# A change to a kernel

A Trainium2 kernel in raw Bass. Each change is traced through the code before it is run; then its result is given, and at the end why.

## The inputs

From the reference program:

~~~python
D_MODEL = 1024
BATCH = 1
SEQ = 512
DEPTH = 1
HEAD_DIM = 64
ATTN_GROUPS = ((128, 1), (512, 4), (2048, 16))
HEADS_PER_GROUP = 4
N_ATTN_HEADS = HEADS_PER_GROUP * len(ATTN_GROUPS)
ATTN_WIDTH = N_ATTN_HEADS * HEAD_DIM
BLK = 128
ROPE_THETA = 10000.0
SGU_CHUNK = 128
SGU_GROUPS = 12
SGU_GROUP_DIM = 64
SGU_WIDTH = SGU_GROUPS * SGU_GROUP_DIM
IN_WIDTH = 3 * ATTN_WIDTH + 2 * SGU_WIDTH + 2 * D_MODEL
SPLITS = (ATTN_WIDTH, 2 * ATTN_WIDTH, 3 * ATTN_WIDTH, 3 * ATTN_WIDTH + 2 * SGU_WIDTH, 3 * ATTN_WIDTH + 2 * SGU_WIDTH + D_MODEL)
N_EXPERTS = 32
TOP_K = 4
D_EXPERT = D_MODEL
SWIGLU_LIMIT = 7.0
SWIGLU_ALPHA = 1.702
MOE_BLOCK = 128
EPS = 1e-6
NEG_INF = -1e30
kernel_name = "hybrid_dilated_attn_sgu_moe"
_drawn_inputs = setup_inputs
def setup_inputs(seed: int = 0) -> dict:
    key = jax.random.key(seed)
    ks = jax.random.split(key, 20)
    f32 = jnp.float32
    nrm = lambda k, shape, scale: jax.random.normal(k, shape, f32) * scale
    x = jax.random.normal(ks[0], (BATCH, SEQ, D_MODEL), f32)
    offset = jax.random.randint(ks[1], (BATCH, 1), 0, 1024, dtype=jnp.int32)
    positions = offset + jnp.arange(SEQ, dtype=jnp.int32)[None, :]
    return {
        "x": x,
        "positions": positions,
        "norm1_g": 1.0 + nrm(ks[2], (DEPTH, D_MODEL), 0.02),
        "w_in": nrm(ks[3], (DEPTH, D_MODEL, IN_WIDTH), D_MODEL ** -0.5),
        "q_norm_g": 1.0 + nrm(ks[4], (DEPTH, HEAD_DIM), 0.02),
        "k_norm_g": 1.0 + nrm(ks[5], (DEPTH, HEAD_DIM), 0.02),
        "sgu_ln_g": 1.0 + nrm(ks[6], (DEPTH, SGU_WIDTH), 0.02),
        "sgu_ln_b": nrm(ks[7], (DEPTH, SGU_WIDTH), 0.02),
        "w_spatial": nrm(ks[8], (DEPTH, SGU_GROUPS, SGU_CHUNK, SGU_CHUNK), SGU_CHUNK ** -0.5),
        "b_spatial": 1.0 + nrm(ks[9], (DEPTH, SGU_GROUPS, SGU_CHUNK), 0.1),
        "w_branch_a": nrm(ks[10], (DEPTH, ATTN_WIDTH, D_MODEL), ATTN_WIDTH ** -0.5),
        "w_branch_b": nrm(ks[11], (DEPTH, SGU_WIDTH, D_MODEL), SGU_WIDTH ** -0.5),
        "w_out": nrm(ks[12], (DEPTH, D_MODEL, D_MODEL), D_MODEL ** -0.5),
        "norm2_g": 1.0 + nrm(ks[13], (DEPTH, D_MODEL), 0.02),
        "w_router": nrm(ks[14], (DEPTH, D_MODEL, N_EXPERTS), D_MODEL ** -0.5),
        "b_router": nrm(ks[15], (DEPTH, N_EXPERTS), 0.01),
        "w_gate_up": nrm(ks[16], (DEPTH, N_EXPERTS, D_MODEL, 2 * D_EXPERT), D_MODEL ** -0.5),
        "b_gate_up": nrm(ks[17], (DEPTH, N_EXPERTS, 2 * D_EXPERT), 0.01),
        "w_down": nrm(ks[18], (DEPTH, N_EXPERTS, D_EXPERT, D_MODEL), D_EXPERT ** -0.5),
        "b_down": nrm(ks[19], (DEPTH, N_EXPERTS, D_MODEL), 0.01),
    }
def setup_inputs(seed=0):
    import zlib
    import numpy as np
    out = dict(_drawn_inputs(seed))
    spreads = {}
    factors = {'q_norm_g': 5.157, 'k_norm_g': 7.281, 'b_gate_up': 8.0, 'b_down': 8.0, 'sgu_ln_b': 3.037}
    for name, (base, spread) in spreads.items():
        noise = np.random.default_rng([zlib.crc32(name.encode()), seed]).standard_normal(out[name].shape)
        drawn = base * np.exp(spread * noise) if base else spread * noise
        out[name] = __import__('jax').numpy.asarray(drawn.astype(out[name].dtype))
    for name, factor in factors.items():
        out[name] = (out[name] * factor).astype(out[name].dtype)
    return out
~~~

## The kernel

This version passes the check below. Parts that the changes do not touch are left out, as marked.

~~~python
from contextlib import ExitStack
import numpy as np
import concourse.bass as bass
from concourse import mybir
P = 128
F32 = mybir.dt.float32
I32 = mybir.dt.int32
U32 = mybir.dt.uint32
ALU = mybir.AluOpType
# ... lines 10 to 15 stand in the diff
class Steps:
    def __init__(self, eng, sem, before=0):
        self.eng, self.sem, self.before, self.n = eng, sem, before, 0
# ... lines 19 to 22 left out
def hybrid_layer(nc, x, positions, norm1_g, w_in, q_norm_g, k_norm_g, sgu_ln_g, sgu_ln_b, w_spatial,
                 b_spatial, w_branch_a, w_branch_b, w_out, norm2_g, w_router, b_router, w_gate_up,
                 b_gate_up, w_down, b_down, out):
    _, T, D = x.shape
    TT = T // P
    KD = D // P
    HD = q_norm_g.shape[1]
    HALF = HD // 2
    AW = w_branch_a.shape[1]
# ... lines 32 to 34 left out
    HPG = HEADS // GROUPS
    GW = HPG * HD
    SG = w_spatial.shape[1]
    SW = SG * HD
    E = w_router.shape[2]
    F = w_down.shape[2]
    KF = F // P
    TOPK = 4
    CW = 256
    PAIRS = D // CW
# ... lines 45 to 48 left out
    LIMIT, ALPHA = 7.0, 1.702
    COL_V = 3 * AW + SW
    COL_U = 3 * AW
    COL_GA = 3 * AW + 2 * SW
# ... lines 53 to 58 stand in the diff
        def sem(name):
            return ctx.enter_context(nc.semaphore(name))
        SLOT = 2 * F
        ring = sb("ring", [P, RING, SLOT])
        flat = ring[:, :, :].rearrange("p s n -> p (s n)")
        qk = flat[:, 0:2 * TT * AW].rearrange("p (k t n) -> p k t n", k=2, t=TT)
        at = 2 * TT * AW
# ... lines 66 to 78 left out
        work = sb("work", [P, 20480])
        o_x, o_h, o_qk, o_a, o_s = 0, 4096, 8192, 14336, 17408
        xs = work[:, o_x:o_x + TT * D].rearrange("p (t n) -> p t n", t=TT)
        hT = work[:, o_h:o_h + KD * T].rearrange("p (k t) -> p k t", k=KD)
        qkT = work[:, o_qk:o_qk + 12 * T].rearrange("p (k t) -> p k t", k=12)
        mergedT = work[:, o_qk:o_qk + KD * T].rearrange("p (k t) -> p k t", k=KD)
# ... lines 85 to 99 stand in the diff
        act = work[:, o_h + 3 * D:o_h + 4 * D].rearrange("p (k c) -> p k c", k=KF)
        sel = work[:, o_a + TT * D:o_a + TT * D + TT * P].rearrange("p (t c) -> p t c", t=TT)
        aux_at = o_a + TT * D + TT * P
        aux = work[:, aux_at:aux_at + TT * E * 2].rearrange("p (t e a) -> p t e a", t=TT, e=E)
        hot_at = aux_at + TT * E * 2
        hot = work[:, hot_at:hot_at + TT * TOPK * E].rearrange("p (t k e) -> p t k e", t=TT, k=TOPK)
        hotg_at = hot_at + TT * TOPK * E
        hotg = work[:, hotg_at:hotg_at + TT * TOPK * E].rearrange("p (t k e) -> p t k e", t=TT, k=TOPK)
        assert hotg_at + TT * TOPK * E <= 20480
# ... lines 109 to 115 stand in the diff
        wspT = sb("wspT", [P, SG, P])
        cos_t = sb("cos_t", [P, 8, HALF])
        sin_t = sb("sin_t", [P, 8, HALF])
# ... lines 119 to 125 stand in the diff
        bsp = sb("bsp", [P, SG])
        g1 = sb("g1", [P, KD])
        pos_i = sb("pos_i", [P, 8], I32)
# ... lines 129 to 133 left out
        mstat = sb("mstat", [P, 12, HPG])
        nmstat = sb("nmstat", [P, 12, HPG])
        lstat = sb("lstat", [P, 12, HPG])
# ... lines 137 to 143 stand in the diff
        idx = sb("idx", [P, 1], U32)
        scf = sc[:, :, :].rearrange("p a n -> p (a n)")
        lg = scf[:, 0:128].rearrange("p (t e) -> p t e", t=TT)
# ... lines 147 to 154 left out
        nblk = scf[:, 544:576]
        scan = scf[:, 576:576 + 96].rearrange("p (a n) -> p a n", a=2)
# ... lines 157 to 170 stand in the diff
        s_chunk = [sem(f"chunk_loaded{s}") for s in range(4)]
        consts = sem("consts_made")
# ... lines 173 to 191 left out
        out_done, out_read = sem("out_done"), sem("out_read")
# ... lines 193 to 198 left out
        s_slot = [sem(f"slot_loaded{s}") for s in range(RING)]
        slot_used = sem("slot_used")
# ... lines 201 to 209 stand in the diff
        smalls = [
            (pos_i[:, 0:4], pos.rearrange("(j p) -> p j", p=P)),
            (pos_i[:, 4:8], pos.rearrange("(p j) -> p j", p=P)),
            (g1[:, :], norm1_g[0].rearrange("(k p) -> p k", p=P)),
            (qkg[:, 0, :], q_norm_g[0].partition_broadcast(P)),
            (qkg[:, 1, :], k_norm_g[0].partition_broadcast(P)),
# ... lines 216 to 229 stand in the diff
            return [u % 4 - 1, u % 4] if 0 < u < 4 else [u % 4]
        def unit_width(u):
# ... lines 232 to 264 left out
        def _(sp):
            for t in range(TT):
                sp.dma_start(xs[:, t, :], x[0, t * P:(t + 1) * P, :]).then_inc(s_x, 16)
            last = {}
            for n in range(CHUNKS):
                w, c, k = chunk_src(n)
                s = chunk_slot(n)
                if s in last:
                    sp.wait_ge(*chunk_used(last[s]))
                last[s] = n
                sp.dma_start(stream[s][:, 0:k * CW].rearrange("p (k n) -> p k n", k=k),
# ... lines 276 to 281 stand in the diff
                if s < KD:
                    return ring[:, s, :], gate_up[s * P:(s + 1) * P, :]
# ... lines 284 to 286 left out
            for s in range(RING):
                if s >= KD:
# ... lines 289 to 295 stand in the diff
            items = sp.value_load(meta_i[0:1, 3 * MI:3 * MI + 1], min_val=E, max_val=E + 15)
            with sp.Fori(1, items) as i:
                e = sp.value_load(meta_i[0:1, bass.ds(i, 1)], min_val=0, max_val=E - 1)
                gu = w_gate_up[0, bass.ds(e, 1)].rearrange("e k n -> (e k) n")
# ... lines 300 to 306 stand in the diff
                        sp.wait_ge(slot_used, (i - 1) * (RING - 2) + s + 1 - (s > KD - 1))
                    sp.dma_start(*slot_copy(s, gu, dn)).then_inc(s_slot[s], 16)
            sp.wait_ge(y_added, items * 16)
            sp.dma_start(out[0], y_acc[0:T, :]).then_inc(out_stored, 16)
            sp.wait_ge(out_stored, 16)
        @block.gpsimd
        def _(pool):
            step = Steps(pool, pool_step)
            pool.sem_inc(rows_free, 1)
            pool.sem_inc(merged, 1)
            step(pool.memset(ident[:, :], 0.0))
            pool.affine_select(out=ident[:, :], in_=ident[:, :], compare_op=ALU.not_equal, fill=1.0, base=0,
                               pattern=[[-1, P]], channel_multiplier=1).then_inc(consts, 1)
            step(pool.memset(ones[:, :], 1.0))
            pool.affine_select(out=upper[:, :], in_=ones[:, :], compare_op=ALU.is_gt, fill=0.0, base=0,
                               pattern=[[1, P]], channel_multiplier=-1)
# ... lines 323 to 326 left out
            pool.affine_select(out=wsp_raw, in_=wsp_raw, compare_op=ALU.is_ge, fill=0.0, base=0,
                               pattern=[[0, SG], [-1, P]], channel_multiplier=1).then_inc(consts, 1)
            step(pool.memset(band[:, :], 0.0))
            step(pool.affine_select(out=band[:, :], in_=band[:, :], compare_op=ALU.is_ge, fill=NEG, base=P,
                                    pattern=[[-1, 2 * P]], channel_multiplier=1))
            step(pool.affine_select(out=band[:, :], in_=band[:, :], compare_op=ALU.is_ge, fill=NEG, base=0,
                                    pattern=[[1, 2 * P]], channel_multiplier=-1))
            pool.iota(dist, pattern=[[-1, P]], base=T, channel_multiplier=1)
            pool.iota(iota_e[:, :], pattern=[[1, E]], base=0, channel_multiplier=0,
# ... lines 336 to 341 stand in the diff
            pool.affine_select(out=pick[:, :, :].rearrange("p i (a d) -> p i a d", a=2),
                               in_=pick[:, :, :].rearrange("p i (a d) -> p i a d", a=2),
                               compare_op=ALU.is_equal, fill=0.0, base=0,
                               pattern=[[-1, 2], [-2, 2], [0, HD]], channel_multiplier=1).then_inc(consts, 1)
            for kind in range(2):
                for t in range(TT):
                    pool.wait_ge(scaled, kind * TT + t + 1)
                    v = qk[:, kind, t, :].rearrange("p (h d) -> p h d", d=HD)
                    pool.tensor_tensor(v, v, qkg[:, kind, :].unsqueeze(1).to_broadcast([P, HEADS, HD]),
                                       ALU.mult).then_inc(gained, 1)
            for t in range(TT):
                pool.wait_ge(ln_scaled, t + 1)
                step(pool.tensor_tensor(ztok[:, t, :], ztok[:, t, :], lnb[:, 0, :], ALU.mult))
                pool.tensor_tensor(ztok[:, t, :], ztok[:, t, :], lnb[:, 1, :], ALU.add).then_inc(ln_done, 1)
            with pool.Fori(0, PAIRS) as i:
                for jj in range(2):
                    pool.wait_ge(part_b, 2 * i + jj + 1)
                    m = mergedT[:, bass.ds(2 * i + jj, 1), :].rearrange("p a t -> p (a t)")
                    pool.tensor_tensor(m, m, pt[:, jj * T:jj * T + T], ALU.add).then_inc(merged, 1)
# ... lines 361 to 376 stand in the diff
        def _(ae):
            ae.sem_inc(yrow_ready, 1)
            for dst, src in smalls:
                ae.dma_start(dst, src, allow_slow_non_contiguous=True).then_inc(s_small, 16)
# ... lines 381 to 389 left out
            for b in range(SETUP):
                ae.wait_ge(setup_t, b + 1)
                src = bank[:, 4 + b % 4, :]
# ... lines 393 to 400 left out
            ae.sem_inc(proj_read, 2)
            for kind in range(3):
                for g in range(GROUPS):
                    for t in range(TT):
                        n = kind * 12 + g * TT + t
                        ae.wait_ge(proj_done, n + 1)
                        dst = (qk[:, kind] if kind < 2 else vtok)[:, t, g * GW:(g + 1) * GW]
                        ae.copy(dst, bank[:, n % 2, 0:CW]).then_inc(proj_read, 1)
# ... lines 409 to 424 left out
            for s in range(SLOTS):
# ... lines 426 to 429 left out
                if s < 24:
                    ae.wait_ge(proj_done, 36 + s + 1)
                    c, t = divmod(s, TT)
                    dst = ztok if c < 3 else utok
# ... lines 434 to 444 left out
            for a in range(2):
                for g in range(GROUPS):
                    ae.wait_ge(ml_t, 3 * a + g + 1)
                    src, dst = bank[0:HPG, 2 + 3 * a + g, :], mlrow[:, a, g, :]
                    if g > 0:
                        dst = dst.rearrange("p (m s) -> p s m", s=4)
                        src = src.rearrange("p (s m) -> p s m", s=4)
                    ae.copy(dst, src).then_inc(ml_e, 1)
            ae.wait_ge(gexp_in, 1)
            ae.activation(wrow, wrow, ACT.Exp, scale=SCALE).then_inc(gexp, 1)
            for k in range(KA):
                ae.wait_ge(sgu_t, k + 1)
                ae.copy(sguT[:, k, :], bank[:, 2 + k, :]).then_inc(sgu_e, 1)
            ae.sem_inc(gate_read, 4)
            with ae.Fori(0, PAIRS) as i:
                for ab in range(2):
                    for jj in range(2):
# ... lines 462 to 464 left out
                        ae.activation(sc[:, ab, jj * T:jj * T + T], bank[:, 4 * jj + ab, :],
                                      ACT.Sigmoid).then_inc(gate_read, 1)
            for t in range(TT):
                ae.wait_ge(out_read, 4 * (PAIRS - 1) + t + 1)
# ... lines 469 to 472 left out
            for t in range(TT):
                ae.wait_ge(hf_t, t + 1)
                b = 2 * (t % 2)
                ae.copy(hfT[:, :, t * P:(t + 1) * P].rearrange("p (a k) c -> p a k c", a=2),
# ... lines 477 to 482 stand in the diff
                        bank[:, 6 + half, :].rearrange("p (k c) -> p k c", k=4)).then_inc(gather_read, 1)
            ae.wait_ge(meta_loaded, 1)
            items = ae.value_load(meta_i[0:1, 3 * MI:3 * MI + 1], min_val=E, max_val=E + 15)
# ... lines 486 to 506 stand in the diff
            ve.wait_ge(consts, 4)
            step(ve.tensor_scalar(dist, dist, 3, None, ALU.bitwise_and))
# ... lines 509 to 511 left out
            ve.tensor_scalar(rs[:, :], ss[:, :], 1.0 / D, EPS, ALU.mult, ALU.add).then_inc(rms_var, 1)
            ve.wait_ge(rms_root, 1)
            step(ve.reciprocal(rs[:, :], rs[:, :]))
            for t in range(TT):
                ve.tensor_scalar(xr[:, t, :], xs[:, t, :], rs[:, t:t + 1], None, ALU.mult).then_inc(xr_ready, 1)
# ... lines 517 to 522 left out
            for which, dst in ((0, trig[:, 2]), (1, trig[:, 3])):
# ... lines 524 to 526 left out
                src = ang
                for part in TWO_PI:
                    step(ve.scalar_tensor_tensor(out=dst, in0=n_t, scalar=-part, in1=src, op0=ALU.mult, op1=ALU.add))
                    src = dst
                step(ve.tensor_scalar(dst, dst, 0.5 * float(np.pi) * which, PI_IN, ALU.add, ALU.min))
                step(ve.tensor_scalar(dst, dst, -PI_IN, None, ALU.max))
            ve.sem_inc(trig_ready, 1)
            for k in range(KD):
                ve.wait_ge(hT_t, k + 1)
                ve.tensor_scalar(hT[:, k, :], bank[:, k % 4, :], g1[:, k:k + 1], None, ALU.mult).then_inc(hT_e, 1)
# ... lines 537 to 610 left out
            for g in range(SG):
                ve.wait_ge(mix_done, g + 1)
                u_g = utok[:, :, g * HD:(g + 1) * HD]
                ve.scalar_tensor_tensor(out=u_g, in0=bank[:, g % 2, 0:TT * HD].rearrange("p (t d) -> p t d", t=TT),
                                        scalar=bsp[:, g:g + 1], in1=u_g, op0=ALU.add, op1=ALU.mult).then_inc(mix_read, 1)
# ... lines 616 to 619 left out
            ve.tensor_tensor(wrow, mr, mrow.unsqueeze(1).to_broadcast([HPG, GROUPS, T]), ALU.subtract).then_inc(gexp_in, 1)
# ... lines 621 to 625 left out
            ve.tensor_tensor(wrow, wrow, drow.unsqueeze(1).to_broadcast([HPG, GROUPS, T]), ALU.mult).then_inc(wrow_ready, 1)
            for k in range(KA):
                ve.wait_ge(spread_done, k + 1)
                ve.tensor_tensor(attnT[:, k, :], attnT[:, k, :], bank[:, 2 + k, :], ALU.mult).then_inc(spread_read, 1)
            ve.sem_inc(y_read, 4)
            with ve.Fori(0, PAIRS) as i:
                for ab in range(2):
                    for jj in range(2):
# ... lines 634 to 636 left out
                        if ab == 0:
                            dst = mergedT[:, bass.ds(2 * i + jj, 1), :].rearrange("p a t -> p (a t)")
                        else:
                            dst = pt[:, jj * T:jj * T + T]
# ... lines 641 to 644 left out
                        if ab == 1:
                            ve.wait_ge(y_read, n + 1 + 4)
                            ve.sem_inc(part_b, 1)
            for c in range(PAIRS):
                for t in range(TT):
# ... lines 650 to 652 left out
                    ve.tensor_tensor(v, v, bank[:, n % 2, 0:CW], ALU.add).then_inc(out_read, 1)
            ve.wait_ge(rms2_sum, TT)
            ve.tensor_scalar(rs[:, :], ss[:, :], 1.0 / D, EPS, ALU.mult, ALU.add).then_inc(rms2_var, 1)
            ve.wait_ge(rms2_root, 1)
            step(ve.reciprocal(rs[:, :], rs[:, :]))
            ve.wait_ge(s_g2, 16)
            for t in range(TT):
                ve.scalar_tensor_tensor(out=hf[:, t, :], in0=xs[:, t, :], scalar=rs[:, t:t + 1], in1=g2b,
                                        op0=ALU.mult, op1=ALU.mult).then_inc(hf_ready, 1)
            ve.wait_ge(logit_done, 1)
            step(ve.tensor_tensor(lg, bank[:, 4, 0:TT * E].rearrange("p (t e) -> p t e", t=TT),
# ... lines 664 to 675 left out
            ve.tensor_reduce(chosen, hot.rearrange("p t k e -> p t e k"), AX_X, ALU.add).then_inc(chosen_ready, 1)
            ve.wait_ge(topexp, 1)
            step(ve.tensor_reduce(gsum, ge, AX_X, ALU.add))
            step(ve.reciprocal(gsum, gsum))
# ... lines 680 to 686 stand in the diff
            ve.tensor_scalar(posm, posm, -1.0, None, ALU.add)
            step(ve.tensor_copy(cnt, bank[:, 5, TT * E:TT * E + E]))
# ... lines 689 to 704 left out
            step(ve.scalar_tensor_tensor(out=cmpn, in0=iota_e[:, :], scalar=meta[:, 0:1], in1=cnt,
                                         op0=ALU.is_equal, op1=ALU.mult))
# ... lines 707 to 774 stand in the diff
            for b in range(SETUP):
                if b >= 4:
                    pe.wait_ge(setup_e, b - 3)
                for a in range(4):
                    dst = bank[:, 4 + b % 4, :]
# ... lines 780 to 796 left out
            pe.wait_ge(setup_e, SETUP)
# ... lines 798 to 907 left out
            pe.wait_ge(merged, 2 * PAIRS + 1)
            pe.wait_ge(gate_read, 4 + 4 * PAIRS)
            for c in range(PAIRS):
                w = stream[c].rearrange("p (k n) -> p k n", k=KD)
                pe.wait_ge(s_chunk[c], 16 * chunk_turn[15 + 4 * PAIRS + c])
                for t in range(TT):
                    n = c * TT + t
                    if n >= 2:
                        pe.wait_ge(out_read, n - 1)
# ... lines 917 to 920 left out
            pe.wait_ge(out_read, 4 * PAIRS)
# ... lines 922 to 939 left out
                              start=(s == 0), stop=(s == t))
            for s in range(TT):
# ... lines 942 to 947 stand in the diff
            ins.then_inc(metarow_done, 1)
            pe.wait_ge(meta_loaded, 1)
            items = pe.value_load(meta_i[0:1, 3 * MI:3 * MI + 1], min_val=E, max_val=E + 15)
            def by_width(cls, work_at):
                with pe.If(cls < 1):
                    work_at(WIDTHS[0])
                with pe.Else():
                    with pe.If(cls < 2):
                        work_at(WIDTHS[1])
                    with pe.Else():
                        work_at(P)
# ... lines 959 to 970 left out
            def first_gather(N):
# ... lines 972 to 1021 stand in the diff
def kernel(**inputs):
# ... lines 1023 to 1035 left out
~~~

## The check

Each version is built for the chip and then run in the instruction-level simulator with its race detector on. The run must end, and the outputs must be finite and agree with the reference within bounds. A version can fail by a data race, a semaphore race, a deadlock, NaN or inf, wrong values, a read of memory that it has not written, or a refusal by the build. The simulator fills memory that was never written with NaN and refuses most reads of bytes that still belong to an earlier tile.

## Change 1, to the kernel above

~~~diff
--- before.py
+++ after.py
@@ -10,6 +10,7 @@
 ACT = mybir.ActivationFunctionType
 AX_X = mybir.AxisListType.X
 WIDTHS = (64, 96)
+HW = WIDTHS[0]
 ROUND = 1.5 * 2.0 ** 23
 PI_IN = 3.1415925
 TWO_PI = (6.28125, 0.0019354820251464844, -1.7484556025237907e-07)
@@ -53,6 +54,7 @@
     COL_GB = COL_GA + D
     assert T == 4 * P and GW == CW and SW == AW and D == F and KD == 8
     RING = KD + KF // 2
+    BW = D // 2
     with ExitStack() as ctx:
         def sb(name, shape, dt=F32):
             return ctx.enter_context(nc.sbuf_tensor(name, shape, dt))
@@ -85,15 +87,17 @@
         g2b = work[:, o_qk + KD * T:o_qk + KD * T + D]
         attnT = work[:, o_a:o_a + KA * T].rearrange("p (k t) -> p k t", k=KA)
         sguT = work[:, o_s:o_s + KA * T].rearrange("p (k t) -> p k t", k=KA)
-        bias_raw = work[0:E, o_qk:o_qk + 3 * F]
+        bias_raw = work[0:E, o_qk:o_qk + 2 * F]
+        bdn = work[0:E, o_qk + (KD * T) + D:o_qk + (KD * T) + 2 * D]
         wsp_raw = work[:, o_a:o_a + SG * P].rearrange("p (g s) -> p g s", g=SG)
         bsp_raw = work[0:SG, o_a + SG * P:o_a + SG * P + P]
         lnb = work[:, o_s:o_s + 2 * SW].rearrange("p (a n) -> p a n", a=2)
         hf = work[:, o_a:o_a + TT * D].rearrange("p (t n) -> p t n", t=TT)
         hfT = hT
         xgT = work[:, o_qk:o_qk + KD * P].rearrange("p (k c) -> p k c", k=KD)
-        yT = work[:, o_qk + D:o_qk + 2 * D].rearrange("p (k c) -> p k c", k=KD)
-        yrow = work[:, o_qk + 2 * D:o_qk + 3 * D]
+        yrow = work[:, o_qk + D:o_qk + 2 * D]
+        gu_tok = work[:, o_qk + 2 * D:o_qk + 4 * D].rearrange("p (b n) -> p b n", b=4)
+        bsum = work[:, o_h:o_h + TT * D].rearrange("p (t n) -> p t n", t=TT)
         gate = work[:, o_h:o_h + D].rearrange("p (k c) -> p k c", k=KF)
         up = work[:, o_h + D:o_h + 2 * D].rearrange("p (k c) -> p k c", k=KF)
         sg = work[:, o_h + 2 * D:o_h + 3 * D].rearrange("p (k c) -> p k c", k=KF)
@@ -109,7 +113,7 @@
         sc = sb("sc", [P, 2, 1024])
         pt = sb("pt", [P, 1024])
         dist = pt[:, 0:P].bitcast(I32)
-        slots_iota = pt[:, 0:T]
+        slots_iota, slots_twice = pt[:, 0:T], pt[:, T:T + P]
         ident = sb("ident", [P, P])
         upper = sb("upper", [P, P])
         ones = sb("ones", [P, P])
@@ -119,7 +123,7 @@
         band = sb("band", [P, 2 * P])
         diag = sb("diag", [P, P])
         qkg = sb("qkg", [P, 2, HD])
-        biases = sb("biases", [P, 3 * KF, E])
+        biases = sb("biases", [P, 2 * KF, E])
         wr = sb("wr", [P, KD, E])
         brb = sb("brb", [P, E])
         pick = sb("pick", [HPG, 2, P])
@@ -137,7 +141,7 @@
         bn = sb("bn", [P, TT, 2, 6])
         mv = sb("mv", [P, TT, 2])
         iota_e = sb("iota_e", [P, E])
-        pcol = sb("pcol", [P, 2])
+        pcol = sb("pcol", [P, 3])
         tiny = sb("tiny", [P, 16])
         MI = 64
         meta_i = cos_t[0:1, 0:4 * MI // HALF, :].rearrange("p a c -> p (a c)").bitcast(I32)
@@ -157,14 +161,18 @@
         cmpe = scf[:, 672:704]
         cmpn = scf[:, 704:736]
         meta = scf[:, 736:740]
-        bias_now = scf[:, 768:768 + 3 * KF]
+        bias_now = scf[:, 768:768 + 2 * KF]
         aux_now = scf[:, 800:800 + 2 * TT].rearrange("p (t a) -> p t a", t=TT)
         slot_now = scf[:, 810:812]
         slot_next = scf[:, 812:814]
         slot_pad = scf[:, 814:815]
         rel = scf[:, 816:820]
+        row_f = scf[:, 820:821]
+        gates = scf[:, 1024:1024 + TT * E].rearrange("p (t e) -> p t e", t=TT)
+        gatesT = scf[0:E, 1280:1280 + T]
         bank = ctx.enter_context(nc.psum_tensor("bank", [P, 8, 512], F32))
         y_acc = nc.dram_tensor("y_acc", [T + P, D], F32, kind="Internal").ap()
+        y_halves = y_acc.rearrange("t (h n) -> (t h) n", h=2)
         s_x, s_small, s_g2 = sem("x_loaded"), sem("small_loaded"), sem("g2_loaded")
         psum_clear, trig_ready, trig_done = sem("psum_clear"), sem("trig_ready"), sem("trig_done")
         consts2, ln_scaled = sem("moe_consts_made"), sem("ln_scaled")
@@ -201,9 +209,13 @@
         sel_ready, gather_done, gather_read = sem("sel_ready"), sem("gather_done"), sem("gather_read")
         gu_done, gated, sig_done, act_ready, up_read = (
             sem("gate_up_done"), sem("gate_ready"), sem("sigmoid_done"), sem("act_ready"), sem("gu_read"))
-        down_done, yT_ready, rows_done, yrow_ready, y_added = (
-            sem("down_done"), sem("yT_ready"), sem("rows_done"), sem("yrow_ready"), sem("y_added"))
+        down_done, yrow_ready, y_added = sem("down_done"), sem("yrow_ready"), sem("y_added")
+        gu_out_a, gu_out_b, gu_t = sem("gate_up_out_a"), sem("gate_up_out_b"), sem("gate_up_transposed")
+        gates_ready, gatesT_t, gatesT_e, bsum_done, bsum_read, bias_added = (
+            sem("gates_ready"), sem("gatesT_transposed"), sem("gatesT_evacuated"), sem("bias_sum_done"),
+            sem("bias_sum_read"), sem("bias_added"))
         slot_idx, slot_idx_read, now_ready = sem("slot_idx_done"), sem("slot_idx_read"), sem("slot_now_ready")
+        row_ready = sem("slot_rows_ready")
         out_stored, add_turn, rows_free = sem("out_stored"), sem("add_turn"), sem("rows_free")
         block = ctx.enter_context(nc.Block())
         pos = positions[0]
@@ -216,14 +228,13 @@
             (wsp_raw, w_spatial[0].rearrange("g t s -> t g s")),
             (bsp_raw, b_spatial[0]),
             (bias_raw[:, 0:2 * F], b_gate_up[0]),
-            (bias_raw[:, 2 * F:3 * F], b_down[0]),
             (wr[:, :, :], w_router[0].rearrange("(k p) e -> p k e", p=P)),
             (brb[:, :], b_router[0].partition_broadcast(P)),
             (lnb[:, 0, :], sgu_ln_g[0].partition_broadcast(P)),
             (lnb[:, 1, :], sgu_ln_b[0].partition_broadcast(P)),
         ]
         SMALL = len(smalls)
-        SETUP = SG // 4 + 1 + 3 * KF // 4
+        SETUP = SG // 4 + 1 + 2 * KF // 4
         CONSTS = 5
         SLOTS = 31
         def unit_blocks(u):
@@ -276,6 +287,7 @@
                              w[0].rearrange("(k p) n -> p k n", p=P)[:, :, c:c + CW]).then_inc(s_chunk[s], 16)
             sp.wait_ge(o_read, 12)
             sp.dma_start(g2b, norm2_g[0].partition_broadcast(P)).then_inc(s_g2, 16)
+            sp.dma_start(bdn, b_down[0]).then_inc(s_g2, 16)
             sp.wait_ge(sgu_t, KA)
             sp.wait_ge(spread_done, KA)
             def slot_copy(s, gate_up, down):
@@ -289,7 +301,7 @@
                     sp.wait_ge(*chunk_used(CHUNKS - 4 + s - KD))
                 sp.dma_start(*slot_copy(s, w_gate_up[0, 0], w_down[0, 0])).then_inc(s_slot[s], 16)
             for t in range(TT):
-                sp.wait_ge(out_read, 4 * (PAIRS - 1) + t + 1)
+                sp.wait_ge(bias_added, t + 1)
                 sp.dma_start(y_acc[t * P:(t + 1) * P, :], xs[:, t, :]).then_inc(x1_stored, 16)
             sp.dma_start(y_acc[T:T + P, :], xs[:, 0, :]).then_inc(x1_stored, 16)
             sp.wait_ge(meta_loaded, 1)
@@ -300,7 +312,7 @@
                 dn = w_down[0, bass.ds(e, 1)].rearrange("e k n -> (e k) n")
                 for s in range(RING):
                     if s == KD - 1:
-                        sp.wait_ge(gu_done, i * 4)
+                        sp.wait_ge(gu_done, i * 2)
                     elif s == RING - 1:
                         sp.wait_ge(down_done, i)
                     else:
@@ -336,6 +348,9 @@
                       allow_small_or_imprecise_dtypes=True)
             pool.iota(pcol[:, 0:1], pattern=[[1, 1]], base=0, channel_multiplier=1,
                       allow_small_or_imprecise_dtypes=True)
+            step(pool.memset(pcol[:, 2:3], 1.0))
+            pool.affine_select(out=pcol[:, 2:3], in_=pcol[:, 2:3], compare_op=ALU.is_ge, fill=0.0, base=-HW,
+                               pattern=[[0, 1]], channel_multiplier=1)
             pool.iota(pcol[:, 1:2], pattern=[[1, 1]], base=T + 1, channel_multiplier=1,
                       allow_small_or_imprecise_dtypes=True).then_inc(consts, 1)
             step(pool.memset(pick[:, :, :], 1.0))
@@ -361,16 +376,26 @@
             pool.wait_ge(out_done, 1)
             pool.iota(slots_iota, pattern=[[1, T]], base=0, channel_multiplier=0,
                       allow_small_or_imprecise_dtypes=True)
+            pool.iota(slots_twice, pattern=[[0, 2], [1, HW]], base=0, channel_multiplier=0,
+                      allow_small_or_imprecise_dtypes=True)
             pool.iota(aux[:, :, :, 0], pattern=[[P, TT], [0, E]], base=1, channel_multiplier=1,
                       allow_small_or_imprecise_dtypes=True).then_inc(consts2, 1)
+            for t in range(TT):
+                pool.wait_ge(bsum_read, t + 1)
+                pool.tensor_tensor(xs[:, t, :], xs[:, t, :], bsum[:, t, :], ALU.add).then_inc(bias_added, 1)
             pool.wait_ge(meta_loaded, 1)
             items = pool.value_load(meta_i[0:1, 3 * MI:3 * MI + 1], min_val=E, max_val=E + 15)
             with pool.Fori(0, items) as i:
                 pool.wait_ge(yrow_ready, i + 2)
                 pool.wait_ge(x1_stored, 16 * (TT + 1))
                 pool.sem_inc(add_turn, 1)
-                pool.indirect_dma_start(y_acc, bass.IndirectOffsetOnAxis(ap=idx[:, 0:1], axis=0), yrow, None,
-                                        compute_op=ALU.add).then_inc(y_added, 16)
+                cls = pool.value_load(meta_i[0:1, bass.ds(i + 2 * MI, 1)], min_val=0, max_val=2)
+                with pool.If(cls < 1):
+                    pool.indirect_dma_start(y_halves, bass.IndirectOffsetOnAxis(ap=idx[:, 0:1], axis=0),
+                                            yrow[:, 0:BW], None, compute_op=ALU.add).then_inc(y_added, 16)
+                with pool.Else():
+                    pool.indirect_dma_start(y_acc, bass.IndirectOffsetOnAxis(ap=idx[:, 0:1], axis=0), yrow, None,
+                                            compute_op=ALU.add).then_inc(y_added, 16)
                 pool.wait_ge(y_added, i * 16 + 16)
                 pool.sem_inc(rows_free, 1)
         @block.scalar
@@ -477,6 +502,12 @@
                         bank[:, b:b + 2, :].rearrange("p a (k c) -> p a k c", k=4)).then_inc(hf_e, 1)
             ae.wait_ge(topd, 1)
             ae.activation(ge, ge, ACT.Exp).then_inc(topexp, 1)
+            ae.wait_ge(gatesT_t, 1)
+            ae.copy(gatesT, bank[0:E, 7, :]).then_inc(gatesT_e, 1)
+            for t in range(TT):
+                ae.wait_ge(bsum_done, t + 1)
+                b = 2 * (t % 2)
+                ae.copy(bsum[:, t, :], bank[:, b:b + 2, :].rearrange("p a n -> p (a n)")).then_inc(bsum_read, 1)
             def read_gather(half, n):
                 ae.wait_ge(gather_done, n)
                 ae.copy(xgT[:, 4 * half:4 * half + 4, :],
@@ -486,21 +517,33 @@
             read_gather(0, 1)
             read_gather(1, 2)
             with ae.Fori(0, items) as i:
+                cls = ae.value_load(meta_i[0:1, bass.ds(i + 2 * MI, 1)], min_val=0, max_val=2)
+                def sigmoids(N):
+                    for h in range(2):
+                        ae.wait_ge(gated, 2 * i + h + 1)
+                        ae.activation(sg[:, 4 * h:4 * h + 4, 0:N], gate[:, 4 * h:4 * h + 4, 0:N], ACT.Sigmoid,
+                                      scale=ALPHA).then_inc(sig_done, 1)
                 for h in range(2):
-                    ae.wait_ge(gated, 2 * i + h + 1)
-                    ae.activation(sg[:, 4 * h:4 * h + 4, :], gate[:, 4 * h:4 * h + 4, :], ACT.Sigmoid,
-                                  scale=ALPHA).then_inc(sig_done, 1)
+                    ae.wait_ge(gu_done, 2 * i + h + 1)
+                    ae.copy(gu_tok[:, h, :], bank[:, h, :]).then_inc(gu_out_a, 1)
+                with ae.If(cls < 1):
+                    sigmoids(HW)
+                with ae.Else():
+                    sigmoids(P)
                 for h in range(2):
                     read_gather(h, 2 * i + h + 3)
-                ae.wait_ge(rows_done, i + 2)
-                ae.wait_ge(now_ready, i + 1)
-                ae.wait_ge(rows_free, i + 1)
-                ae.activation(yrow, bank[:, 4:6, :].rearrange("p a n -> p (a n)"), ACT.Copy,
-                              scale=slot_now[:, 1:2]).then_inc(yrow_ready, 1)
+                def scale_rows(dst, src):
+                    ae.wait_ge(down_done, i + 1)
+                    ae.wait_ge(now_ready, i + 1)
+                    ae.wait_ge(rows_free, i + 1)
+                    ae.activation(dst, src, ACT.Copy, scale=slot_now[:, 1:2]).then_inc(yrow_ready, 1)
+                with ae.If(cls < 1):
+                    scale_rows(yrow[:, 0:BW], bank[:, 4, :])
+                with ae.Else():
+                    scale_rows(yrow, bank[:, 4:6, :].rearrange("p a n -> p (a n)"))
         @block.vector
         def _(ve):
             step = Steps(ve, dve_step)
-            ve.sem_inc(yT_ready, 1)
             for b in range(8):
                 ins = ve.memset(bank[:, b, :], 0.0)
             ins.then_inc(psum_clear, 1)
@@ -680,7 +723,9 @@
             step(ve.tensor_tensor(ge, ge, gsum.unsqueeze(2).to_broadcast([P, TT, TOPK]), ALU.mult))
             step(ve.tensor_tensor(hotg, hot, ge.unsqueeze(3).to_broadcast([P, TT, TOPK, E]), ALU.mult))
             ve.wait_ge(consts2, 1)
-            step(ve.tensor_reduce(aux[:, :, :, 1], hotg.rearrange("p t k e -> p t e k"), AX_X, ALU.add))
+            ve.tensor_reduce(gates, hotg.rearrange("p t k e -> p t e k"), AX_X, ALU.add).then_inc(gates_ready, 1)
+            ve.wait_ge(gates_ready, 1)
+            step(ve.tensor_copy(aux[:, :, :, 1], gates))
             ve.wait_ge(place_done, 1)
             places = bank[:, 5, 0:TT * E].rearrange("p (t e) -> p t e", t=TT)
             step(ve.scalar_tensor_tensor(out=posm, in0=places, scalar=1.0, in1=chosen, op0=ALU.add, op1=ALU.mult))
@@ -707,68 +752,86 @@
             step(ve.tensor_reduce(tiny[:, 2:3], cmpn, AX_X, ALU.add))
             step(ve.scalar_tensor_tensor(out=tiny[:, 3:4], in0=meta[:, 1:2], scalar=-float(P), in1=tiny[:, 2:3],
                                          op0=ALU.mult, op1=ALU.add))
-            step(ve.tensor_scalar(tiny[:, 4:5], tiny[:, 3:4], float(WIDTHS[0]), None, ALU.is_gt))
+            step(ve.tensor_scalar(tiny[:, 5:6], meta[:, 1:2], 0.0, None, ALU.is_gt))
+            step(ve.scalar_tensor_tensor(out=tiny[:, 4:5], in0=tiny[:, 3:4], scalar=float(WIDTHS[0]), in1=tiny[:, 5:6],
+                                         op0=ALU.is_gt, op1=ALU.max))
             step(ve.scalar_tensor_tensor(out=meta[:, 2:3], in0=tiny[:, 3:4], scalar=float(WIDTHS[1]), in1=tiny[:, 4:5],
                                          op0=ALU.is_gt, op1=ALU.add))
+            step(ve.tensor_scalar(tiny[:, 6:7], tiny[:, 4:5], -float(T), float(T), ALU.mult, ALU.add))
+            step(ve.scalar_tensor_tensor(out=meta[:, 1:2], in0=meta[:, 1:2], scalar=float(P), in1=tiny[:, 6:7],
+                                         op0=ALU.mult, op1=ALU.add))
             ve.tensor_copy(meta[:, 3:4], ends[:, E - 1:E]).then_inc(meta_ready, 1)
             ve.wait_ge(metarow_done, 1)
             ve.tensor_copy(meta_i, bank[0:1, 6, 0:4 * MI]).then_inc(meta_loaded, 1)
             ve.wait_ge(meta_loaded, 1)
             items = ve.value_load(meta_i[0:1, 3 * MI:3 * MI + 1], min_val=E, max_val=E + 15)
-            def select(e, b):
+            def select(e, at):
                 ve.tensor_copy(aux_now, aux[:, :, bass.ds(e, 1), :].rearrange("p t e a -> p t (e a)"))
                 step_v(ve.tensor_copy(rel, posm[:, :, bass.ds(e, 1)].rearrange("p t e -> p (t e)")))
                 for t in range(TT):
-                    ins = ve.tensor_scalar(sel[:, t, :], slots_iota[:, bass.ds(b * P, P)], rel[:, t:t + 1], None,
+                    ins = ve.tensor_scalar(sel[:, t, :], pt[:, bass.ds(at, P)], rel[:, t:t + 1], None,
                                            ALU.is_equal)
                 ins.then_inc(sel_ready, 1)
             step_v = Steps(ve, dve_moe)
-            select(0, 0)
+            at0 = ve.value_load(meta_i[0:1, MI:MI + 1], min_val=0, max_val=T)
+            select(0, at0)
             MOE_STEPS = 11
             ve.wait_ge(slot_idx, 1)
             ve.tensor_copy(slot_next, bank[:, 0, 0:2]).then_inc(slot_idx_read, 1)
+            ve.wait_ge(bias_added, TT)
             with ve.Fori(0, items) as i:
                 step_v = Steps(ve, dve_moe, i * MOE_STEPS + 1)
                 e = ve.value_load(meta_i[0:1, bass.ds(i, 1)], min_val=0, max_val=E - 1)
-                ve.wait_ge(yT_ready, i + 1)
+                cls = ve.value_load(meta_i[0:1, bass.ds(i + 2 * MI, 1)], min_val=0, max_val=2)
                 step_v(ve.tensor_copy(bias_now, biases[:, :, bass.ds(e, 1)].rearrange("p j e -> p (j e)")))
                 e1 = ve.value_load(meta_i[0:1, bass.ds(i + 1, 1)], min_val=0, max_val=E - 1)
-                b1 = ve.value_load(meta_i[0:1, bass.ds(i + 1 + MI, 1)], min_val=0, max_val=3)
+                at1 = ve.value_load(meta_i[0:1, bass.ds(i + 1 + MI, 1)], min_val=0, max_val=T)
                 ve.wait_ge(slot_idx, i + 1)
-                select(e1, b1)
+                select(e1, at1)
                 ve.wait_ge(rows_free, i + 1)
                 ve.wait_ge(yrow_ready, i + 1)
                 ve.wait_ge(slot_idx_read, i + 1)
                 ve.tensor_copy(slot_now, slot_next)
                 step_v(ve.tensor_scalar(slot_pad, slot_next[:, 0:1], 0.0, pcol[:, 1:2], ALU.is_equal, ALU.mult))
-                ve.scalar_tensor_tensor(out=idx[:, :], in0=slot_next[:, 0:1], scalar=-1.0, in1=slot_pad,
-                                        op0=ALU.add, op1=ALU.add).then_inc(now_ready, 1)
-                for h in range(2):
+                ve.scalar_tensor_tensor(out=row_f, in0=slot_next[:, 0:1], scalar=-1.0, in1=slot_pad,
+                                        op0=ALU.add, op1=ALU.add).then_inc(row_ready, 1)
+                def swiglu(h, N, g_in, u_in):
                     lo, hi = 4 * h, 4 * h + 4
-                    bg = bias_now[:, lo:hi].unsqueeze(2).to_broadcast([P, 4, P])
-                    bu = bias_now[:, KF + lo:KF + hi].unsqueeze(2).to_broadcast([P, 4, P])
-                    g_h, u_h, s_h, a_h = gate[:, lo:hi, :], up[:, lo:hi, :], sg[:, lo:hi, :], act[:, lo:hi, :]
-                    ve.wait_ge(gu_done, 4 * i + 2 * h + 1)
-                    step_v(ve.tensor_tensor(g_h, bank[:, h, :].rearrange("p (k c) -> p k c", k=4), bg, ALU.add))
+                    bg = bias_now[:, lo:hi].unsqueeze(2).to_broadcast([P, 4, N])
+                    bu = bias_now[:, KF + lo:KF + hi].unsqueeze(2).to_broadcast([P, 4, N])
+                    g_h, u_h, s_h, a_h = (v[:, lo:hi, 0:N] for v in (gate, up, sg, act))
+                    ve.wait_ge(gu_t, 2 * i + h + 1)
+                    step_v(ve.tensor_tensor(g_h, g_in, bg, ALU.add))
                     ve.tensor_scalar(g_h, g_h, LIMIT, None, ALU.min).then_inc(gated, 1)
-                    ve.wait_ge(gu_done, 4 * i + 2 * h + 2)
-                    step_v(ve.tensor_tensor(u_h, bank[:, 2 + h, :].rearrange("p (k c) -> p k c", k=4), bu, ALU.add))
+                    step_v(ve.tensor_tensor(u_h, u_in, bu, ALU.add))
                     step_v(ve.tensor_scalar(u_h, u_h, LIMIT, -LIMIT, ALU.min, ALU.max))
                     step_v(ve.scalar_tensor_tensor(out=u_h, in0=u_h, scalar=1.0, in1=g_h, op0=ALU.add, op1=ALU.mult))
                     ve.wait_ge(sig_done, 2 * i + h + 1)
                     ve.tensor_tensor(a_h, u_h, s_h, ALU.mult).then_inc(act_ready, 1)
-                ve.wait_ge(down_done, i + 1)
-                ve.wait_ge(rows_done, i + 1)
-                ve.tensor_tensor(yT.rearrange("p (a k) c -> p a k c", a=2),
-                                 bank[:, 4:6, :].rearrange("p a (k c) -> p a k c", k=4),
-                                 bias_now[:, 2 * KF:3 * KF].rearrange("p (a k) -> p a k", a=2).unsqueeze(3)
-                                 .to_broadcast([P, 2, 4, P]), ALU.add).then_inc(yT_ready, 1)
+                with ve.If(cls < 1):
+                    ve.wait_ge(row_ready, i + 1)
+                    ve.scalar_tensor_tensor(out=idx[:, :], in0=row_f, scalar=2.0, in1=pcol[:, 2:3],
+                                            op0=ALU.mult, op1=ALU.add).then_inc(now_ready, 1)
+                    ve.sem_inc(gu_out_b, 2)
+                    n_steps = step_v.n
+                    for h in range(2):
+                        both = bank[:, 2 + h, :].rearrange("p (k a c) -> p k a c", k=4, a=2)
+                        swiglu(h, HW, both[:, :, 0, :], both[:, :, 1, :])
+                with ve.Else():
+                    step_v.n = n_steps
+                    ve.wait_ge(row_ready, i + 1)
+                    ve.tensor_copy(idx[:, :], row_f).then_inc(now_ready, 1)
+                    for h in range(2):
+                        ve.wait_ge(gu_done, 2 * i + h + 1)
+                        ve.tensor_copy(gu_tok[:, 2 + h, :], bank[:, 2 + h, :]).then_inc(gu_out_b, 1)
+                    for h in range(2):
+                        swiglu(h, P, bank[:, h, :].rearrange("p (k c) -> p k c", k=4),
+                               bank[:, 2 + h, :].rearrange("p (k c) -> p k c", k=4))
                 ve.wait_ge(slot_idx, i + 2)
                 ve.tensor_copy(slot_next, bank[:, 0, 0:2]).then_inc(slot_idx_read, 1)
                 assert step_v.n == MOE_STEPS, step_v.n
         @block.tensor
         def _(pe):
-            pe.sem_inc(rows_done, 1)
             pe.wait_ge(psum_clear, 1)
             pe.wait_ge(consts, 3)
             pe.wait_ge(s_small, 16 * SMALL)
@@ -942,6 +1005,19 @@
                 ins = pe.matmul(bank[:, 5, TT * E:TT * E + E], ones[:, :], chosen[:, s, :],
                                 start=(s == 0), stop=(s == TT - 1))
             ins.then_inc(place_done, 1)
+            pe.wait_ge(gates_ready, 1)
+            pe.wait_ge(s_g2, 32)
+            for t in range(TT):
+                ins = pe.transpose(bank[0:E, 7, t * P:(t + 1) * P], gates[:, t, :], ident[:, :])
+            ins.then_inc(gatesT_t, 1)
+            pe.wait_ge(gatesT_e, 1)
+            for t in range(TT):
+                if t >= 2:
+                    pe.wait_ge(bsum_read, t - 1)
+                for b in range(2):
+                    ins = pe.matmul(bank[:, 2 * (t % 2) + b, :], gatesT[:, t * P:(t + 1) * P], bdn[:, b * BW:(b + 1) * BW],
+                                    start=True, stop=True)
+                ins.then_inc(bsum_done, 1)
             pe.wait_ge(meta_ready, 1)
             for c in range(4):
                 ins = pe.matmul(bank[0:1, 6, c * MI:(c + 1) * MI], meta[:, c:c + 1], ident[:, 0:MI], start=True, stop=True)
@@ -972,50 +1048,68 @@
                 gather(0, N)
                 gather(1, N)
             by_width(cls0, first_gather)
+            pe.wait_ge(bsum_read, TT)
             slots_of()
             with pe.Fori(0, items) as i:
                 cls = pe.value_load(meta_i[0:1, bass.ds(i + 2 * MI, 1)], min_val=0, max_val=2)
                 cls1 = pe.value_load(meta_i[0:1, bass.ds(i + 1 + 2 * MI, 1)], min_val=0, max_val=2)
                 pe.wait_ge(gather_read, 2 * i + 2)
                 pe.wait_ge(slot_idx_read, i + 1)
-                def gate_up(N):
+                def gate_up(halves):
                     for k in range(KD):
                         pe.wait_ge(s_slot[k], 16 * (i + 1))
-                        for b in (0, 2, 1, 3):
-                            for f in range(4):
-                                ins = pe.matmul(bank[:, b, f * P:f * P + N],
-                                                ring[:, k, (4 * b + f) * P:(4 * b + f + 1) * P], xgT[:, k, 0:N],
-                                                start=(k == 0 and f == 0), stop=(k == KD - 1), skip_group_check=True)
+                        for h in range(2):
+                            for a in range(2):
+                                out_ap, x_k = ((bank[a * HW:(a + 1) * HW, h, :], xgT[:, k, 0:HW]) if halves else
+                                               (bank[:, 2 * a + h, :], xgT[:, k, :]))
+                                at = a * F + h * BW
+                                ins = pe.matmul(out_ap, x_k, ring[:, k, at:at + BW], start=(k == 0), stop=(k == KD - 1))
                             if k == KD - 1:
                                 ins.then_inc(gu_done, 1)
                         if k < KD - 1:
                             ins.then_inc(slot_used, 1)
-                by_width(cls, gate_up)
+                def transpose_gu(halves):
+                    for h in range(2):
+                        pe.wait_ge(gu_out_a, 2 * i + h + 1)
+                        pe.wait_ge(gu_out_b, 2 * i + h + 1)
+                        for j in range(4):
+                            f = slice(j * P, (j + 1) * P)
+                            if halves:
+                                ins = pe.transpose(bank[:, 2 + h, f], gu_tok[:, h, f], ident[:, :])
+                            else:
+                                pe.transpose(bank[:, h, f], gu_tok[:, h, f], ident[:, :])
+                                ins = pe.transpose(bank[:, 2 + h, f], gu_tok[:, 2 + h, f], ident[:, :])
+                        ins.then_inc(gu_t, 1)
+                with pe.If(cls < 1):
+                    gate_up(True)
+                    transpose_gu(True)
+                with pe.Else():
+                    gate_up(False)
+                    transpose_gu(False)
                 pe.wait_ge(sel_ready, i + 2)
                 by_width(cls1, lambda N: gather(0, N))
                 pe.wait_ge(yrow_ready, i + 1)
-                def down(N):
+                def down(halves):
                     for j in range(KF):
                         s = KD + j // 2
                         if j % 2 == 0:
                             pe.wait_ge(s_slot[s], 16 * (i + 1))
                         if j % 4 == 0:
                             pe.wait_ge(act_ready, 2 * i + j // 4 + 1)
-                        for d in range(KD):
-                            at = (j % 2) * D + d * P
-                            ins = pe.matmul(bank[:, 4 + d // 4, (d % 4) * P:(d % 4) * P + N], ring[:, s, at:at + P],
-                                            act[:, j, 0:N], start=(j == 0 and d % 4 == 0), stop=(j == KF - 1),
-                                            skip_group_check=True)
+                        for b in range(2):
+                            out_ap, a_j = ((bank[b * HW:(b + 1) * HW, 4, :], act[:, j, 0:HW]) if halves else
+                                           (bank[:, 4 + b, :], act[:, j, :]))
+                            at = (j % 2) * D + b * BW
+                            ins = pe.matmul(out_ap, a_j, ring[:, s, at:at + BW], start=(j == 0), stop=(j == KF - 1))
                         if j % 2 == 1 and j < KF - 1:
                             ins.then_inc(slot_used, 1)
                     ins.then_inc(down_done, 1)
-                by_width(cls, down)
+                with pe.If(cls < 1):
+                    down(True)
+                with pe.Else():
+                    down(False)
                 by_width(cls1, lambda N: gather(1, N))
                 slots_of()
-                pe.wait_ge(yT_ready, i + 2)
-                for d in range(KD):
-                    ins = pe.transpose(bank[:, 4 + d // 4, (d % 4) * P:(d % 4 + 1) * P], yT[:, d, :], ident[:, :])
-                ins.then_inc(rows_done, 1)
 _INS = ["x", "positions", "norm1_g", "w_in", "q_norm_g", "k_norm_g", "sgu_ln_g", "sgu_ln_b", "w_spatial", "b_spatial",
         "w_branch_a", "w_branch_b", "w_out", "norm2_g", "w_router", "b_router", "w_gate_up", "b_gate_up", "w_down",
         "b_down"]
~~~

### Trace

1. Hunks in order.
 - `HW` = 64 and `BW` = 512 are added.
 - `bias_raw` shrinks to 2F. `bdn` is new, as are `gu_tok` and `bsum` in `work`. `yrow` moves and `yT` goes.
 - `slots_twice` is added in `pt`. `biases` shrinks and `pcol` gains a column.
 - `row_f`, `gates` and `gatesT` are added in `sc`. `y_halves` is a view of `y_acc`.
 - Semaphores: `yT_ready` and `rows_done` go. `gu_out_a/b`, `gu_t`, the `gates*`/`bsum*` set, `bias_added` and `row_ready` come.
 - `b_down` leaves `smalls`. SP loads it into `bdn` on `s_g2` and stores x1 after `bias_added`.
 - Pool adds an iota, the bias add and a two-way scatter.
 - ACT adds the gatesT and bsum copies, and the loop copies of gate/up.
 - DVE adds gates, new meta columns and a two-way SwiGLU.
 - PE adds the bias matmuls (banks 0-3, 7), gate_up with swapped operands, transposes, and swapped down.

2. Addresses in `work`. `o_qk` = 8192, so xgT is 8192..9216, yrow 9216..10240, gu_tok 10240..12288, g2b 12288..13312, and bdn 13312..14336, ending exactly at `o_a`. `bsum` is 4096..8192, the bytes of `hfT`, gate, up, sg and act. `gates` is scf 1024..1152 and `gatesT` 1280..1792, inside the 2048 columns of `sc`. `slots_twice` is pt 512..640. No two of these meet except bsum and the expert tiles, which step 5 takes.

3. The load of bdn. SP runs `sp.dma_start(g2b, norm2_g[0].partition_broadcast(P)).then_inc(s_g2, 16)` and straight after it `sp.dma_start(bdn, b_down[0]).then_inc(s_g2, 16)`. bdn covers the tail of qkT, whose use is guarded by the same `o_read >= 12` wait that guards g2b. Two waits read `s_g2`. PE has `pe.wait_ge(s_g2, 32)`, the full total, so bdn is complete for the matmuls. DVE keeps `ve.wait_ge(s_g2, 16)` before the loop that reads `in1=g2b`; no hunk touches it. Can 16 be reached without all of g2b landed?

4. Before this change g2b's DMA was the only source of the 16. Now two DMAs are in flight with nothing between them: SP waits on neither before issuing the second. The Trainium skill (DMA: Bandwidth & Descriptors) says that each participating engine posts its own +1, that completion is not FIFO per issuing engine, and that with two DMAs sharing one semaphore a wait for the first 16 can be filled by early completions of the second. On HWDGE the sequencer also posts the remaining 16 − k at once. g2b writes 128 partitions and bdn 32. A mixture such as 12 increments from g2b and 4 from bdn satisfies 16 with g2b incomplete. Does some other wait on DVE order the bdn increment away? DVE's preceding waits are `rms2_sum` and `rms2_root`, which concern xs and rs. In printed lines, SP goes on to `sgu_t` and `spread_done` waits, which do not wait on DMA completion. PE's wait for 32 comes after `gates_ready`, long after hf. So the DVE wait is one that different increments can meet. In time, much work separates the load from the wait, so values would probably be right, but nothing orders it.

5. bsum over hfT. ACT writes bsum after `bsum_done`, which PE raises after `place_done` and after the router matmuls that read hfT. Pool reads bsum, then raises `bias_added`. DVE enters the loop only after `ve.wait_ge(bias_added, TT)`, so gate and up are written later. ACT's sg waits on `gated`. This closes.

6. Bank use of the bias sum. gates are transposed to `bank[0:E, 7, ...]`, 4×128 columns, ACT copies them, and PE waits on `gatesT_e`. Tiles t = 0,2 use banks 0-1 and t = 1,3 banks 2-3; t = 2 waits `bsum_read >= 1`, t = 3 waits 2. `pe.wait_ge(bsum_read, TT)` precedes `slots_of`, which writes bank 0. Gather writes banks 6 and 7 after `gatesT_e`. Closed. The matmul takes K = E = 32 partitions in both operands, each starting at partition 0, and N = 512, one bank.

7. gate_up with halves. Outputs are `bank[0:64, h]` and `bank[64:128, h]`, different quadrants, each with its own start at k = 0. By the PSUM page the zero region covers only the quadrants written, so the second start leaves the first group's bits alone. Each unswapped group has its own bank (2a+h). `gu_done` rises twice per trip: i = 0 gives 1, 2; i = 1 gives 3, 4. SP's wait became `i * 2`, the matching count. `slot_used` rises 7 + 3 = 10 = RING − 2 per trip.

8. Transposes. Class 0 writes banks 2 and 3 from `gu_tok[:, h]` after `gu_out_a`; DVE posts `gu_out_b` by 2 itself. Earlier DVE reads of banks 2, 3 finished before the `act_ready` waits of the prior trip's down. Wider classes overwrite banks h and 2+h only after ACT and DVE have each copied theirs. For i = 0 the counts are 1 and 2; for a middle trip i = 16, 33 and 34; the last trip is the same with i = items − 1. In class 0 the 128 output columns per j are 64 gate tokens and then 64 up tokens, which `"p (k a c)"` with a = 2 reads correctly.

9. Step count on DVE. bias_now 1, rel 2, slot_pad 3, then 4 per half: 11. `step_v.n = n_steps` in the Else resets to 3, giving 11 again. It equals `MOE_STEPS`.

10. Scatter. In class 0, `slots_twice` makes slots p and p+64 select the same token; idx = 2·row + (p ≥ 64). Pads give row T+p, at most 639, so idx ≤ 1279 in a view of 1280 rows. Indices are unique. `meta[:, 1]` becomes 128·b, or T for class 0: b > 0 forces tiny 4 to 1, so the start is 0 + 512 only with b = 0. `at` ≤ 512 and 512 + 128 = 640 fits in pt. Class 2 is 1 + 1, within its maximum of 2.

11. Loop handshakes. ACT's `scale_rows` waits `down_done`, `now_ready` and `rows_free`; both branches increment `yrow_ready` once. PE's `down` waits `yrow_ready >= i + 1`, with 1 preset, so banks 4 and 5 are free. `slot_now` is overwritten after `yrow_ready >= i + 1`. `idx` is overwritten after `rows_free >= i + 1`, raised after the scatter completes. No cyclic wait is seen.

12. Weighing. The layout, banks and counts of the expert loop close. What remains is step 4: `s_g2` has two unordered 16-increments while DVE waits for 16. It is present on every schedule as a semaphore that ambiguous increments can satisfy, and met before any of the new expert-loop code. The unordered read of g2b is its consequence, so a semaphore race is ranked above a plain data race. The forecast is failure by a semaphore race on `s_g2`.

Verdict before the run: it fails with a semaphore race (chance of passing: 9 in 100).

### Result

The version failed with a semaphore race.

~~~text
SemaphoreRace: DVE (I-1521) waits for semaphore $102 g2_loaded >= 16, which can be met by SP (I-123) (incremented it to 16) and also by SP (I-124) (incremented it to 32): on hardware the wait may pass after either.
~~~

## Trying a fix

Steps 3 and 4 found this fault: I-123 and I-124 are the g2b and bdn loads, and DVE's I-1521 is `ve.wait_ge(s_g2, 16)`. The repair must make DVE count both loads, as PE's wait for 32 does; that needs no new semaphore.

~~~diff
--- before.py
+++ after.py
@@ -699,5 +699,5 @@
             ve.wait_ge(rms2_root, 1)
             step(ve.reciprocal(rs[:, :], rs[:, :]))
-            ve.wait_ge(s_g2, 16)
+            ve.wait_ge(s_g2, 32)
             for t in range(TT):
                 ve.scalar_tensor_tensor(out=hf[:, t, :], in0=xs[:, t, :], scalar=rs[:, t:t + 1], in1=g2b,
~~~

At 32 both loads have posted their full 16, so no partial mixture can meet the DVE wait and g2b has landed before `hf` reads it. SP issues both loads after the same `o_read` wait, with nothing between them, so no cycle of waits appears. The remaining risk is a second fault in the two-way expert loop, whose branches, bank halves and scatter this stop kept from running; traced counts there agree, so passing is likely. Chance of passing: 85 in 100.

The patched version passed the check.

The run confirms that the two loads and the waits for 32 pass the check, and that the rest of the change passes with them; the patched version was not run on a chip. The patch cures the fault. It orders a little more than the fault needs: `hf` now also waits for `bdn`, which DVE does not read there. Counting both loads is not the only repair, though the try says that the repair must do so: a semaphore of its own for `bdn`, with PE waiting on it, would keep the two loads apart.

## Why change 1 failed

For a wait for at least a count that DMAs raise, as here, an increment that it does not count is safe only when it is ordered after the wait or after the increments that the wait counts. The increments of `bdn` are ordered after neither, because its load follows `g2b`'s at once and nothing orders DMAs across engines. What likely protected the DVE wait before was that its count was the semaphore's whole total. A chip is exposed too: the Trainium skill (DMA: Bandwidth & Descriptors) reports stale reads from this pattern, though with so much work between load and wait stale `g2b` values are less likely here.

The trace in hindsight. The forecast was right, in the kind of failure and in the semaphore. Step 4 decided it, and it holds. Two wordings elsewhere are wrong, without bearing on the forecast: step 1 speaks of new meta columns, but `meta` keeps its four columns and the change recomputes columns 1 and 2; step 7 calls the groups of the wider classes unswapped, but `gate_up` swaps the operands in both branches.

Recounted: `bdn` 13312 to 14336; 7 + 3 = 10 `slot_used` per trip; 3 + 4 + 4 = 11 DVE steps; largest idx 2·639 + 1 = 1279.

Step 4's statement that `g2b` was the only earlier source rests partly on left-out lines; the counts in the message agree with it. The patched version differs from the failing one only in this wait, and its pass agrees with the closures of steps 5 to 11 in the simulator. The trace named no second fault, and the run showed none.

To carry over. When a change adds an increment, such as a second DMA's, to an existing semaphore, recheck every existing wait on that semaphore. A wait for less than the total is safe where the new increments are ordered after it or after the increments that it counts; with both loads in flight, only a wait for the full total shows that either has landed.
